# A change to a kernel

A Trainium2 kernel in raw Bass. Each change is traced through the code before it is run; then its result is given, and at the end why.

## The inputs

From the reference program:

~~~python
D_MODEL = 1024
BATCH = 1
SEQ = 512
DEPTH = 2
GRID_W = 64
CTX_LEN = 256
MIX_WIDTH = D_MODEL
F_GROUPS = 4
F_CH = MIX_WIDTH // 2 // F_GROUPS
F_WIDTH = F_GROUPS * F_CH
H_DIFF = 4
DH = MIX_WIDTH // 2 // H_DIFF // 2
DV = 2 * DH
QK_WIDTH = H_DIFF * 2 * DH
ATT_WIDTH = H_DIFF * DV
F0 = 0
Q0 = F0 + F_WIDTH
K0 = Q0 + QK_WIDTH
V0 = K0 + QK_WIDTH
G0 = V0 + ATT_WIDTH
EVEN_IN = G0 + MIX_WIDTH
CONV_WIDTH = MIX_WIDTH
CONV_K = 3
ODD_IN = 4 * CONV_WIDTH
N_EVEN = (DEPTH + 1) // 2
N_ODD = DEPTH // 2
ROPE_BASE = 10000.0
Q_BLOCK = 128
EPS = 1e-6
ATTN_SCALE = DH ** -0.5
HEAD_DIM = 64
A_HEADS = 8
A_KV = 2
B_HEADS = 8
B_KV = 2
C_HEADS = 16
D_FF = 2816
WINDOW = 128
NA_KH = 8
NA_KW = 16
ROPE_THETA = 10000.0
EVEN_IN_2 = (A_HEADS + 2 * A_KV + B_HEADS + 2 * B_KV) * HEAD_DIM
EVEN_OUT = (A_HEADS + B_HEADS) * HEAD_DIM
ODD_IN_2 = 3 * C_HEADS * HEAD_DIM
ODD_OUT = C_HEADS * HEAD_DIM
NEG_INF = -1e30
_drawn_inputs = setup_inputs
def setup_inputs(seed=0):
    out = dict(first_inputs(seed))
    for name, value in second_inputs(seed + 1).items():
        if name != "x":
            out[name + "_2"] = value
    return out
def setup_inputs(seed=0):
    import zlib
    import numpy as np
    out = dict(_drawn_inputs(seed))
    spreads = {}
    factors = {'even_q_norm': 8.0,
     'even_k_norm': 8.0,
     'even_lambda_q1': 8.0,
     'even_subln': 6.927,
     'mix_norm_2': 2.692,
     'a_q_norm_2': 8.0,
     'a_k_norm_2': 8.0,
     'b_sink_2': 64.0,
     'c_rel_bias_2': 7.107}
    for name, (base, spread) in spreads.items():
        noise = np.random.default_rng([zlib.crc32(name.encode()), seed]).standard_normal(out[name].shape)
        drawn = base * np.exp(spread * noise) if base else spread * noise
        out[name] = __import__('jax').numpy.asarray(drawn.astype(out[name].dtype))
    for name, factor in factors.items():
        out[name] = (out[name] * factor).astype(out[name].dtype)
    return out
~~~

## The kernel

This version passes the check below. Parts that the changes do not touch are left out, as marked.

~~~python
import math
from contextlib import ExitStack
import concourse.bass as bass
from concourse import mybir
import numpy as np
P = 128
F32 = mybir.dt.float32
F32R = mybir.dt.float32r
ALU = mybir.AluOpType
ACT = mybir.ActivationFunctionType
AX = mybir.AxisListType
D = 1024
TOK = 512
CTX = 256
KEYS = TOK + CTX
DH = 64
DFF = 2816
# ... lines 18 to 21 left out
KT = D // P
JT = DFF // P
GW = 8 * P
RAW = 4
SPLIT = 2
# ... lines 27 to 34 left out
RAW0, SPL0 = {}, {}
# ... lines 36 to 68 left out
def build(nc, wstream, vecs, lams, xt, ctxt, cmat, rope, dft, wmask, nmask, nbias, out):
    with ExitStack() as ctx:
        def sb(name, shape, dt=F32):
            return ctx.enter_context(nc.sbuf_tensor(name, shape, dt))
        def sem(name):
            return ctx.enter_context(nc.semaphore(name))
# ... lines 75 to 81 left out
        rt = sb("rt", [P, 4, TOK])
        tb = sb("tb", [P, 8, TOK])
        nb = sb("nb", [P, 5, TOK])
# ... lines 85 to 88 left out
        pb = ctx.enter_context(nc.psum_tensor("pb", [P, 8, 512], F32))
# ... lines 90 to 96 left out
        HA = [area(0, KT, KEYS), area(KT * KEYS, KT, KEYS)]
        DFTN = [[area(14336 + 4096 * m + 2048 * s, 4, TOK) for s in range(2)] for m in range(2)]
        FAB = [[area(22528 + 2048 * b + 1024 * s, 4, 256) for s in range(2)] for b in range(2)]
        FU = [[area(26624 + 1024 * b + 512 * s, 1, TOK)[:, 0, :] for s in range(2)] for b in range(2)]
        DFTC = [area(28672 + 256 * s, 1, 256)[:, 0, :] for s in range(2)]
        KA = [area(14336 + 3072 * s, 4, KEYS) for s in range(2)]
        QA = [area(20480 + 2048 * s, 4, TOK) for s in range(2)]
        VA = [area(24576 + 3072 * s, 6, TOK) for s in range(2)]
        PTA = [area(3072 * s, 6, TOK) for s in range(2)]
        YA = [area(6144 + 4096 * s, KT, TOK) for s in range(2)]
        H = [area(4096 * s, KT, TOK) for s in range(2)]
        A_FFN = [area(8192 + JT * TOK * s, JT, TOK) for s in range(2)]
        YO = [area(8192 + 4096 * s, KT, TOK) for s in range(2)]
        E_Q = [[area(8192 + 6144 * g + 2048 * s, 4, TOK) for s in range(2)] for g in range(2)]
        E_K = [[area(8192 + 6144 * g + 4096 + 512 * s, 1, TOK)[:, 0, :] for s in range(2)] for g in range(2)]
        E_V = [[area(8192 + 6144 * g + 5120 + 512 * s, 4, P) for s in range(2)] for g in range(2)]
        E_PT = [[area(4096 * b + 2048 * s, 4, TOK) for s in range(2)] for b in range(2)]
        Y2 = [area(22528 + 4096 * s, KT, TOK) for s in range(2)]
        O_VY = [area(8192 + 4608 * s, 9, TOK) for s in range(2)]
# ... lines 116 to 119 left out
        O_P = [tb[:, :, :].rearrange("p a b -> p (a b)")[:, 3 * P * i:3 * P * (i + 1)] for i in range(6)]
# ... lines 121 to 126 left out
        C_WIN = tb[:, 3, 0:KT * 14].rearrange("p (k c) -> p k c", k=KT)
        S_BANKS = (4, 5, 0)
        C_BANKS = (4, 5, 3)
        CT_BANKS = (6, 2)
        P_ROWS = (0, 1, 2, 4)
        PASSES = ((0, 0), (0, 1), (1, 0))
        W = (w_hi, w_lo)
# ... lines 134 to 137 left out
        s_group = sem("groups_multiplied")
        s_ada = sem("ada_groups_multiplied")
        s_ev = sem("banks_evacuated")
        s_ld = {n: sem("loaded_" + n) for n in ("vec", "mat", "x", "ctx", "rope", "dft", "dftc", "x2", "wmask", "lams",
# ... lines 142 to 146 left out
        s_dft_hi, s_dft_lo = sem("dft_hi"), sem("dft_lo")
# ... lines 148 to 161 left out
        at = {n: sem("attn_" + n) for n in ("s", "mx", "e", "p", "t", "hi", "lo", "o", "ob", "osq", "oss", "oln", "ors",
                                            "y", "yhi", "ylo")}
# ... lines 164 to 170 left out
        TILE0, tiles = {}, 0
# ... lines 172 to 178 left out
        FFN_NEXT = {"ffn0": "n3", "ffn1": "n5", "ffn2": "n6", "ffn3": "n8"}
        FFN_NUM = {"ffn0": 0, "ffn1": 1, "ffn2": 2, "ffn3": 3}
        LATER = {"n2": ("ffn1_g", 0), "n4": ("ffn2_g", 0), "n5": ("ffn1_g", 8), "n7": ("ffn2_g", 8)}
# ... lines 182 to 219 left out
        def _(pool):
# ... lines 221 to 246 left out
            for seg, groups in SEGMENTS:
                if seg.startswith("ada"):
                    continue
                g0, n0 = RAW0[seg], SPL0[seg]
                if seg == "even2_out":
                    split(g0, n0)
                    split(g0 + 1, n0 + 1)
# ... lines 254 to 265 left out
                    for i in range(2, groups):
                        split(g0 + i, n0 + i)
                    continue
                if seg == "odd2_qk":
                    pool.wait_ge(s_ld["nmask"], 16)
                    pool.wait_ge(ns["lo"], norm0("n6", "lo") + KT)
# ... lines 272 to 275 left out
                    for i in range(3):
                        split(g0 + i, n0 + i)
                    for u in range(64):
                        bias_mask(u)
                        i = (u + 10) // 4
                        if (u + 10) % 4 == 0 and i < groups:
                            split(g0 + i, n0 + i)
                    continue
                for j in range(RAW):
                    split(g0 + j, n0 + j, guard=n0 + j >= SPLIT)
                if groups > RAW:
                    with pool.Fori(1, groups // RAW) as t:
                        for j in range(RAW):
                            split(g0 + j, n0 + j, t)
        @block.tensor
        def _(pe):
            def arrived(n, t=0):
                pe.wait_ge(s_split, t + (n + 1))
            def bank_free(tile_no, t=0):
                if not (isinstance(t, int) and tile_no + t < 4):
                    pe.wait_ge(s_ev, t + (tile_no - 3))
            def group(bank, n, rhs, ready=None, t=0, kn=KT, k0=0, first=True, last=True,
                      middle=None):
                arrived(n, t)
                for k in range(kn):
                    if middle and k == kn // 2:
                        middle()
                    if ready:
                        ready(k0 + k)
                    for i, (a, b) in enumerate(PASSES):
                        mm = pe.matmul(pb[:, bank, :], W[a][:, n % SPLIT, k * P:(k + 1) * P], rhs(b, k0 + k),
# ... lines 307 to 312 stand in the diff
            def h_ready(norm, part="lo"):
                return lambda k: pe.wait_ge(ns[part], norm0(norm, part) + k + 1)
            pe.wait_ge(s_csil, 1)
            for i in range(COUNT["ada0"]):
                pe.wait_ge(s_raw[i % RAW], 16 * (i // RAW + 1))
                q = i // 4
                for kk in range(2):
                    k = 2 * (i % 4) + kk
                    mm = pe.matmul(pb[0:8, 0, :], C_WIN[:, k, 6 - 2 * q:14 - 2 * q],
                                   raw[:, i % RAW, kk * TOK:(kk + 1) * TOK],
                                   start=(i == 0 and kk == 0), stop=(i == COUNT["ada0"] - 1 and kk == 1))
                mm.then_inc(s_ada, 1)
            def turn_rows(n, src, bank):
                for q in range(4):
                    mm = pe.transpose(pb[:, bank, n * q:n * q + n], src[0:n, q * P:(q + 1) * P], ident[0:n, 0:n])
                mm.then_inc(s_turned, 1)
            def ada_group(i):
# ... lines 330 to 332 left out
                for kk in range(2):
                    k = 2 * (i % 4) + kk
                    mm = pe.matmul(pb[0:8, 0, :], c_win[:, k, 7 - q:15 - q],
                                   raw[:, g % RAW, kk * TOK:(kk + 1) * TOK], start=(i == 0 and kk == 0),
                                   stop=(i == COUNT["ada1"] - 1 and kk == 1))
                mm.then_inc(s_ada, 1)
            pe.wait_ge(s_ld["mat"], 16)
            sum_squares("n0")
# ... lines 341 to 350 stand in the diff
                    pe.wait_ge(s_dft_lo, 3)
                for t in range(4):
                    if t % 2 == 0 and g > 0:
                        pe.wait_ge(s_fab_lo, 2 * g - 1 + t // 2)
                    for i, (a, b) in enumerate(PASSES):
                        mm = pe.matmul(pb[:, 4 + t // 2, 256 * (t % 2):256 * (t % 2) + 256],
                                       FU[g % 2][a][:, t * P:(t + 1) * P], DFTC[b], start=(i == 0), stop=(i == 2))
                    if t % 2:
                        mm.then_inc(s_f1, 1)
            def fourier2(g):
# ... lines 361 to 365 left out
                for t in range(4):
                    for part in range(2):
                        for i, (a, b) in enumerate(PASSES):
                            mm = pe.matmul(pb[:, 6, :], FAB[g % 2][a][:, t, part * P:(part + 1) * P],
                                           DFTN[part][b][:, t, :], start=(t == 0 and part == 0 and i == 0),
                                           stop=(t == 3 and part == 1 and i == 2))
                mm.then_inc(s_f2, 1)
            for m in range(6 + 1):
                if m < 4:
                    bank_free(TILE0["fourier"] + m)
                    group(m % 4, SPL0["fourier"] + m, lambda b, k: HA[b][:, k, 0:TOK])
# ... lines 377 to 380 left out
            def qk_extra(c):
# ... lines 382 to 386 left out
                if roped:
                    seg, m = CALLS[c][:2]
                    pe.wait_ge(s_ev, TILE0[seg] + m + 1)
# ... lines 390 to 392 left out
            for m in range(4):
                n = SPL0["k"] + m
                bank_free(TILE0["k"] + m)
                if m >= 2:
                    pe.wait_ge(s_qcx, m - 1)
                pe.wait_ge(s_ev, TILE0["k"] + m - 1 if m >= 2 else TILE0["k"])
                arrived(n)
                for k in range(KT):
# ... lines 401 to 403 left out
                    for i, (a, b) in enumerate(PASSES):
                        w = W[a][:, n % SPLIT, k * P:(k + 1) * P]
                        go, end = k == 0 and i == 0, k == KT - 1 and i == 2
                        pe.matmul(pb[:, m % 4, :], w, HA[b][:, k, 0:TOK], start=go, stop=end)
                        mm = pe.matmul(pb[:, (m + 2) % 4, 0:CTX], w, HA[b][:, k, TOK:KEYS], start=go, stop=end)
                mm.then_inc(s_group, 1)
            for m in range(4):
                bank_free(TILE0["q"] + m)
# ... lines 412 to 418 left out
                group(m % 4, SPL0["q"] + m, lambda b, k: HA[b][:, k, 0:TOK], middle=extras)
            pe.wait_ge(s_ev, TILE0["v"])
            pe.wait_ge(s_qrs, 16)
            for i in range(4):
                n = SPL0["v"] + i
                arrived(n)
                for kk in range(2):
                    k = 2 * i + kk
                    for t in range(6):
                        for q, (a, b) in enumerate(PASSES):
                            mm = pe.matmul(pb[:, t, :], HA[a][:, k, t * P:(t + 1) * P],
                                           W[b][:, n % SPLIT, kk * TOK:(kk + 1) * TOK],
# ... lines 431 to 433 left out
                mm.then_inc(s_group, 1)
            def scores_a(u, m):
# ... lines 436 to 440 left out
                for i, (a, b) in enumerate(PASSES):
                    q = QA[a][rows, h, t * P:(t + 1) * P]
                    pe.matmul(pb[:, 4 + 2 * m, :], q, KA[b][rows, h, 0:TOK], start=(i == 0), stop=(i == 2))
                    mm = pe.matmul(pb[:, 5 + 2 * m, 0:CTX], q, KA[b][rows, h, TOK:KEYS],
                                   start=(i == 0), stop=(i == 2))
                mm.then_inc(at["s"], 1)
            def turn_a(u):
                pe.wait_ge(at["p"], u + 1)
                for half in range(2):
                    if u >= 1:
                        pe.wait_ge(at["lo"], 2 * (u - 1) + half + 1)
                    for c in range(3):
                        k = 3 * half + c
                        mm = pe.transpose(pb[:, 2 + half, c * P:(c + 1) * P],
                                          tb[:, 3 * (u % 2):3 * (u % 2) + 3, :].rearrange("p a b -> p (a b)")
                                          [:, k * P:(k + 1) * P], ident)
                    mm.then_inc(at["t"], 1)
            def values_a(h):
                pe.wait_ge(at["lo"], 8 * (h + 1))
                if h >= 1:
                    pe.wait_ge(at["oln"], h)
                for k in range(6):
                    for i, (a, b) in enumerate(PASSES):
                        mm = pe.matmul(pb[:, 1, :], VA[a][:, k, h * P:(h + 1) * P], PTA[b][:, k, :],
                                       start=(k == 0 and i == 0), stop=(k == 5 and i == 2))
                mm.then_inc(at["o"], 1)
            def out_sums_a(h):
                pe.wait_ge(at["osq"], h + 1)
                pe.matmul(pb[:, 1, :], ones, nb[:, 1, :], start=True, stop=True).then_inc(at["oss"], 1)
            pe.wait_ge(s_vlo, 2)
            pe.wait_ge(s_qlo, 12)
            for u in range(19):
# ... lines 473 to 475 left out
                if u == 0:
                    pe.wait_ge(s_ev, TILE0["even_out"])
# ... lines 478 to 482 left out
                if 1 <= u <= 16:
                    turn_a(u - 1)
                if u < 16:
                    ada_group(2 * u + 1)
                if u % 4 == 2 and u >= 6:
# ... lines 488 to 518 stand in the diff
                        for c in range(3):
# ... lines 520 to 526 stand in the diff
                bank_free(tile_no)
                def extras():
                    if 1 <= m <= 6:
                        qk_extra(12 + m - 1)
                    if m >= 9:
                        qk_extra(18 + m - 9)
                group(m % 4, SPL0["even2"] + m, lambda b, k: H[b][:, k, :], h_ready("n3") if m == 0 else None,
                      middle=extras)
                if m in (7, 8):
                    pe.wait_ge(s_ev, tile_no)
                    for t in range(4):
                        mm = pe.transpose(pb[:, m - 3, t * P:(t + 1) * P], tb[:, m - 1, t * P:(t + 1) * P], ident)
                    mm.then_inc(s_vt, 1)
# ... lines 540 to 542 left out
            def scores_b(u):
# ... lines 544 to 547 left out
                lo, hi = (0, 4) if g == 0 else (chunks_of(j)[0], chunks_of(j)[-1] + 1)
                for q, (a, b) in enumerate(PASSES):
                    mm = pe.matmul(pb[:, S_BANKS[u % 3], 0:(hi - lo) * P], E_Q[g][a][rows, i, j * P:(j + 1) * P],
                                   E_K[g][b][rows, lo * P:hi * P], start=(q == 0), stop=(q == 2))
                mm.then_inc(bt["s"], 1)
            def turn_b(u):
                g, i, s, j = unit_b(u)
                pe.wait_ge(bt["p"], u + 1)
                if u >= 2:
                    pe.wait_ge(bt["lo"], u - 1)
                n = 4 if g == 0 else len(chunks_of(j))
                for c in range(n):
                    mm = pe.transpose(pb[:, 6 + u % 2, c * P:(c + 1) * P], tb[:, P_ROWS[u % 4], c * P:(c + 1) * P],
                                      ident)
                mm.then_inc(bt["t"], 1)
            GLOBAL = [(k, 0, 4) for k in range(4)]
            BANDED = [(1, 0, 4), (0, 0, 2), (2, 1, 4), (3, 2, 4)]
            def values_b(n):
                head, c = divmod(n, 4)
                g = head // 8
                if c == 0:
                    pe.wait_ge(bt["lo"], 4 * head + 4)
                    if head >= 2:
                        pe.wait_ge(bt["ylo"], head - 1)
# ... lines 572 to 574 left out
                for q, (a, b) in enumerate(PASSES):
                    mm = pe.matmul(pb[:, 2 + head % 2, q0 * P:q1 * P], E_V[g][a][:, k, :],
                                   E_PT[head % 2][b][:, k, q0 * P:q1 * P],
                                   start=(c == 0 and q == 0), stop=(c == 3 and q == 2))
                if c == 3:
                    mm.then_inc(bt["o"], 1)
            pe.wait_ge(s_ev, TILE0["even2"] + 12)
# ... lines 582 to 587 left out
                    turn_b(u - 3)
                if u >= 7:
                    values_b(u - 7)
            for m in range(8):
                bank_free(TILE0["even2_out"] + m)
                if m == 2:
# ... lines 594 to 605 stand in the diff
                    for kk in range(2):
                        k = 2 * i + kk
                        if half == 0:
# ... lines 609 to 615 stand in the diff
            def scores_c(u):
                h, j = divmod(u, 4)
                if u >= 3:
                    pe.wait_ge(ct["mx"], u - 2)
                pe.wait_ge(s_ev, TILE0["odd2_qk"] + 2 * (h // 2) + 2)
                rows = slice(64 * (h % 2), 64 * (h % 2) + 64)
                lo, hi = chunks_of(j)[0], chunks_of(j)[-1] + 1
                qq, kk = O_QK[(h // 2) % 2]
                for i, (a, b) in enumerate(PASSES):
                    mm = pe.matmul(pb[:, C_BANKS[u % 3], 0:(hi - lo) * P], qq[a][rows, j * P:(j + 1) * P],
                                   kk[b][rows, lo * P:hi * P], start=(i == 0), stop=(i == 2))
                mm.then_inc(ct["s"], 1)
            def turn_c(u):
                pe.wait_ge(ct["p"], u + 1)
                if u >= 2:
                    pe.wait_ge(ct["lo"], u - 1)
                for c in range(len(chunks_of(u % 4))):
                    mm = pe.transpose(pb[:, CT_BANKS[u % 2], c * P:(c + 1) * P], O_P[u % 6][:, c * P:(c + 1) * P],
                                      ident)
                mm.then_inc(ct["t"], 1)
            def values_c(n):
                h, c = divmod(n, 4)
                if c == 0:
                    pe.wait_ge(ct["lo"], 4 * h + 4)
                    if h >= 1:
                        pe.wait_ge(ct["ylo"], h)
# ... lines 642 to 644 left out
                for i, (a, b) in enumerate(PASSES):
                    mm = pe.matmul(pb[:, 7, q0 * P:q1 * P], O_VY[a][:, h // 2 + 1, k * P:(k + 1) * P],
                                   O_PT[h % 2][b][:, (3 * k + q0) * P:(3 * k + q1) * P],
                                   start=(c == 0 and i == 0), stop=(c == 3 and i == 2))
                if c == 3:
                    mm.then_inc(ct["o"], 1)
# ... lines 651 to 657 stand in the diff
                        mm = pe.matmul(pb[:, m % 2, :], W[a][:, m % SPLIT, k * P:(k + 1) * P], H[b][:, k, :],
                                       start=(k == 0 and i == 0), stop=(k == KT - 1 and i == 2))
                if piece == 3:
                    mm.then_inc(s_group, 1)
            assert SPL0["odd2_qk"] % SPLIT == 0
            for n in range(9):
# ... lines 664 to 668 left out
                    turn_c(u - 3)
                if u + 9 < 64:
                    qk_piece(u + 9)
                if u >= 7:
                    values_c(u - 7)
            for m in range(8):
# ... lines 675 to 681 stand in the diff
            act.dma_start(vec[:, :], vecs).then_inc(s_ld["vec"], 16)
# ... lines 683 to 689 stand in the diff
                act.activation(sq[k % 2][:, 0:n], src, ACT.Square).then_inc(ns["sq"], 1)
            def norm_rstd(norm, bank=7, n=TOK, dst=rstd):
                act.wait_ge(ns["ss"], norm0(norm, "ss") + 1)
                if norm == "n0c":
                    act.wait_ge(ns["rs"], norm0(norm, "rs"))
                act.activation(sd[:, 0:n], pb[:, bank, 0:n], ACT.Ln, scale=1.0 / D, bias=eps_col)\
                    .then_inc(ns["ln"], 1)
                act.wait_ge(ns["ln"], norm0(norm, "ln") + 1)
                act.activation(dst[:, 0:n], sd[:, 0:n], ACT.Exp, scale=-0.5).then_inc(ns["rs"], 1)
            def norm_hi(norm, k, dst, t_in, shift=None):
                act.wait_ge(ns["t"], norm0(norm, "t") + k + 1)
                if shift is None:
                    act.activation(dst, t_in, ACT.Copy).then_inc(ns["hi"], 1)
                else:
                    act.activation(dst, t_in, ACT.Identity, bias=shift).then_inc(ns["hi"], 1)
            eps_col = tiny[:, 0:1]
            act.wait_ge(s_ld["vec"], 16)
# ... lines 707 to 713 left out
            act.wait_ge(s_ld["x"], 16)
            for k in range(KT):
                norm_square("n0", k, x[:, k, :])
            act.wait_ge(s_ld["ctx"], 16)
            act.wait_ge(ns["ss"], norm0("n0", "ss") + 1)
# ... lines 719 to 722 left out
            norm_rstd("n0")
            norm_rstd("n0c", 6, CTX, sq[0])
            act.wait_ge(s_ada, COUNT["ada0"])
            act.activation(tb[0:8, 2, :], pb[0:8, 0, :], ACT.Copy).then_inc(s_row, 1)
            for k in range(KT):
# ... lines 728 to 744 stand in the diff
                    act.wait_ge(s_group, SPL0["fourier"] + m + 1)
                    if m >= 2:
                        act.wait_ge(s_f1, 2 * (m - 1))
                    act.activation(FU[m % 2][0], pb[:, m % 4, :], ACT.Copy).then_inc(s_fu_hi, 1)
                if 1 <= m < 5:
                    g = m - 1
                    for half in range(2):
                        act.wait_ge(s_f1, 2 * g + half + 1)
                        if g >= 2:
                            act.wait_ge(s_f2, g - 1)
                        act.activation(FAB[g % 2][0][:, 2 * half:2 * half + 2, :].rearrange("p a b -> p (a b)"),
                                       pb[:, 4 + half, :], ACT.Copy).then_inc(s_fab_hi, 1)
# ... lines 757 to 759 left out
            def qk_rest(c, dst):
                _, _, gain, _, roped, n = CALLS[c]
                if gain is not None:
# ... lines 763 to 766 left out
                    act.activation(nb[:, 4, 0:n], sd[:, 0:n], ACT.Exp, scale=-0.5).then_inc(s_qrs, 1)
                act.wait_ge(s_qm, c + 1)
                act.activation(dst, tb[:, 4, 0:n], ACT.Copy).then_inc(s_qhi, 1)
            act.wait_ge(s_f2, 4)
            act.dma_start(tb[:, 7, 0:256], lams).then_inc(s_ld["lams"], 16)
            for m in range(4):
                act.wait_ge(s_group, SPL0["k"] + m + 1)
# ... lines 774 to 777 left out
            for m in range(4):
                act.wait_ge(s_group, SPL0["q"] + m + 1)
                qk_square(8 + m, m % 4)
                qk_rest(8 + m, QA[0][:, m, :])
            for t in (4, 5, 0, 1, 2, 3):
                act.wait_ge(s_group, SPL0["v"] + 4)
                act.activation(VA[0][:, t, :], pb[:, t, :], ACT.Copy).then_inc(s_vhi, 1)
# ... lines 785 to 788 left out
            for m in range(4):
                act.wait_ge(s_group, SPL0["v"] + 4)
                act.activation(YA[0][:, m, :], x[:, m, :], ACT.Copy).then_inc(at["yhi"], 1)
            for u in range(19):
                if u == 17:
                    act.wait_ge(s_ada, COUNT["ada0"] + COUNT["ada1"])
                    act.activation(tb[0:8, 7, :], pb[0:8, 0, :], ACT.Copy).then_inc(s_row, 1)
# ... lines 796 to 805 left out
                if 1 <= u <= 16:
# ... lines 807 to 809 left out
                    for half in range(2):
                        act.wait_ge(at["t"], 2 * v + half + 1)
                        act.activation(PTA[0][:, 3 * half:3 * half + 3, (v % 4) * P:(v % 4) * P + P],
# ... lines 813 to 842 left out
            def hi_tiles(norm, shift=None, permute=False):
                for k in range(KT):
                    act.wait_ge(ns["t"], norm0(norm, "t") + k + 1)
                    dst, src = H[0][:, k, :], tb[:, k % 2, :]
                    if permute:
                        dst, src = col_order(dst), by_column(src)
# ... lines 849 to 854 left out
            hi_tiles("n1", 56)
# ... lines 856 to 862 left out
            def ffn(name):
                t0, i, nxt = TILE0[name], FFN_NUM[name], FFN_NEXT[name]
                with act.Fori(0, JT // 2) as t:
                    for j in range(2):
                        act.wait_ge(s_ev, t * 4 + (t0 + 2 * j + 1))
                        act.activation(tb[:, 2 + j, :], tb[:, j, :], ACT.Silu).then_inc(ft["s"], 1)
                        act.wait_ge(ft["a"], t * 2 + (JT * i + j + 1))
                        act.activation(tile(A_FFN[0], t * 2 + j), tb[:, 6 + j, :], ACT.Copy)\
                            .then_inc(ft["ahi"], 1)
                act.preload_act_table_set(LN_EXP)
                tail(nxt, t0 + 44)
# ... lines 874 to 879 left out
            for m in range(12):
                if m not in (6, 7):
                    act.wait_ge(s_group, SPL0["even2"] + m + 1)
# ... lines 883 to 886 left out
                if m in (8, 9):
                    act.wait_ge(s_vt, m - 7)
                    act.activation(E_V[m - 8][0].rearrange("p a b -> p (a b)"), pb[:, m - 4, :], ACT.Copy)\
                        .then_inc(s_vhi, 1)
            act.wait_ge(s_qlo, 22)
            act.dma_start(tb[:, 3, 0:3 * P], wmask).then_inc(s_ld["wmask"], 16)
            for u in range(64 + 7):
                if 3 <= u < 67:
# ... lines 895 to 900 left out
                    act.activation(E_PT[head % 2][0][:, c0:c0 + cs, j * P:(j + 1) * P],
                                   pb[:, 6 + v % 2, 0:cs * P].rearrange("p (a b) -> p a b", a=cs),
                                   ACT.Copy).then_inc(bt["hi"], 1)
# ... lines 904 to 917 left out
                if u >= 7 and (u - 7) % 4 == 3:
# ... lines 919 to 922 left out
                    act.activation(Y2[0][rows, 4 * g + i, :], pb[rows, 2 + head % 2, :], ACT.Copy)\
                        .then_inc(bt["yhi"], 1)
            tail("n4", TILE0["even2_out"])
            act.dma_start(rt[:, 0:3, :].rearrange("p a b -> p (a b)")[:, 0:1280], nmask)\
                .then_inc(s_ld["nmask"], 16)
            ffn("ffn1")
            ffn("ffn2")
            hi_tiles("n6", permute=True)
            for half in range(2):
# ... lines 932 to 938 stand in the diff
                act.dma_start(rt[:, 2:4, :].rearrange("p a b -> p (a b)")[:, 256 + 384 * b:640 + 384 * b],
                              nbias[h]).then_inc(s_nb[b], 16)
            def qk_hi(m):
                i, w = divmod(m, 2)
                if i >= 2:
                    act.wait_ge(ct["s"], 8 * (i - 1))
                act.wait_ge(s_group, SPL0["odd2_qk"] + m + 1)
                act.activation(O_QK[i % 2][w][0], pb[:, m % 2, :], ACT.Copy, scale=SCALE if w == 0 else 1.0)\
# ... lines 947 to 951 left out
            for u in range(64 + 7):
                if u % 4 == 3 and (u + 5) // 4 < 16:
                    qk_hi((u + 5) // 4)
                if 3 <= u < 67:
# ... lines 956 to 962 left out
                    act.activation(pt_tiles(v, 0), pb[:, CT_BANKS[v % 2], 0:cs * P]
                                   .rearrange("p (a b) -> p a b", a=cs), ACT.Copy).then_inc(ct["hi"], 1)
# ... lines 965 to 972 left out
                if u >= 7 and (u - 7) % 4 == 3:
# ... lines 974 to 976 left out
                    act.activation(O_VY[0][rows, h // 2, :], pb[rows, 7, :], ACT.Copy).then_inc(ct["yhi"], 1)
            tail("n7", TILE0["odd2_out"])
# ... lines 979 to 984 left out
        def _(dve):
# ... lines 986 to 1001 left out
            dve.wait_ge(s_ld["x"], 16)
            for k in range(KT):
                norm_add("n0", k)
            dve.wait_ge(ns["ss"], norm0("n0", "ss") + 1)
# ... lines 1006 to 1030 left out
                    dve.tensor_tensor(dst_lo, t_buf, dst_hi, ALU.subtract).then_inc(ns["lo"], 1)
# ... lines 1032 to 1059 left out
            for m in range(6):
# ... lines 1061 to 1066 left out
                if 1 <= m < 5:
                    g = m - 1
                    for half in range(2):
                        dve.wait_ge(s_fab_hi, 2 * g + half + 1)
                        dst = [FAB[g % 2][s][:, 2 * half:2 * half + 2, :].rearrange("p a b -> p (a b)")
# ... lines 1072 to 1202 left out
            def norm_tiles(norm, scale, shift=None, permute=False):
                dve.wait_ge(ns["rs"], norm0(norm, "rs") + 1)
                for k in range(KT + 1):
                    if k < KT:
                        norm_now(norm, k, x[:, k, :], rstd, scale(k), tb[:, k % 2, :])
                    if k >= 1:
                        q = k - 1
                        lo, hi, t_in = H[1][:, q, :], H[0][:, q, :].bitcast(F32), tb[:, q % 2, :]
                        if permute:
                            lo, hi, t_in = col_order(lo), col_order(hi), by_column(t_in)
                        norm_lo(norm, q, lo, hi, t_in, None if shift is None else shift(q))
            tail("n1", "even_out", 1, SPL0["even_out"], TILE0["even_out"], lambda m: par[:, 48 + m:49 + m])
            norm_tiles("n1", lambda k: par[:, 64 + k:65 + k], lambda k: par[:, 56 + k:57 + k])
# ... lines 1216 to 1220 left out
            with dve.Fori(0, 8) as t:
# ... lines 1222 to 1226 left out
                n0, t0 = SPL0["odd_in"], TILE0["odd_in"]
# ... lines 1228 to 1248 left out
            def ffn(name, permute=False):
                n0, t0, i = SPL0[name], TILE0[name], FFN_NUM[name]
# ... lines 1251 to 1272 left out
            for m in range(12):
                dve.wait_ge(s_group, SPL0["even2"] + m + 1)
                if m in (6, 7):
                    dve.tensor_copy(tb[:, m, :], pb[:, m % 4, :]).then_inc(s_ev, 1)
                else:
                    qk_gain(c, m % 4)
                    qk_done(c, TILE0["even2"] + m + 1, *dest[m])
# ... lines 1280 to 1286 left out
            for u in range(64 + 7):
                if u < 64:
# ... lines 1289 to 1294 left out
                    else:
                        cs = chunks_of(j)
                        n, first = P * len(cs), (cs[0] - j + 1) * P
                        if u == 32:
                            dve.wait_ge(s_ld["wmask"], 16)
# ... lines 1300 to 1315 left out
                if 3 <= u < 67:
# ... lines 1317 to 1319 left out
                    dst = [E_PT[head % 2][s][:, c0:c0 + cs, j * P:(j + 1) * P] for s in range(2)]
                    dve.wait_ge(bt["hi"], v + 1)
                    dve.tensor_tensor(dst[1], pb[:, 6 + v % 2, 0:cs * P].rearrange("p (a b) -> p a b", a=cs),
                                      dst[0].bitcast(F32), ALU.subtract).then_inc(bt["lo"], 1)
                if u >= 7 and (u - 7) % 4 == 3:
# ... lines 1325 to 1328 left out
                    dve.tensor_tensor(Y2[1][rows, 4 * g + i, :], pb[rows, 2 + head % 2, :],
                                      Y2[0][rows, 4 * g + i, :].bitcast(F32), ALU.subtract)\
                        .then_inc(bt["ylo"], 1)
            tail("n4", "even2_out", 1, SPL0["even2_out"], TILE0["even2_out"], lambda m: 1.0)
            ffn("ffn1")
            ffn("ffn2")
            norm_tiles("n6", lambda k: vcol("mix_g", 8 + k), permute=True)
            for half in range(2):
# ... lines 1337 to 1343 stand in the diff
                dve.wait_ge(ct["qk_hi"], m + 1)
                dve.scalar_tensor_tensor(O_QK[i % 2][w][1], pb[:, m % 2, :], SCALE if w == 0 else 1.0,
                                         O_QK[i % 2][w][0].bitcast(F32), ALU.mult, ALU.subtract)\
                    .then_inc(s_ev, 1)
            qk_lo(0)
            qk_lo(1)
            for u in range(64 + 7):
# ... lines 1351 to 1369 left out
                if 3 <= u < 67:
# ... lines 1371 to 1373 left out
                    dve.tensor_tensor(pt_tiles(v, 1), pb[:, CT_BANKS[v % 2], 0:cs * P]
                                      .rearrange("p (a b) -> p a b", a=cs), pt_tiles(v, 0).bitcast(F32),
                                      ALU.subtract).then_inc(ct["lo"], 1)
                if u >= 7 and (u - 7) % 4 == 3:
# ... lines 1378 to 1380 left out
                    dve.tensor_tensor(O_VY[1][rows, h // 2, :], pb[rows, 7, :], O_VY[0][rows, h // 2, :].bitcast(F32),
                                      ALU.subtract).then_inc(ct["ylo"], 1)
            tail("n7", "odd2_out", 1, SPL0["odd2_out"], TILE0["odd2_out"], lambda m: 1.0, permute=True)
# ... lines 1384 to 1388 left out
def constants():
# ... lines 1390 to 1392 left out
    def rotation(half):
        m = np.zeros((P, P), f)
        for i in range(P):
            if i % (2 * half) < half:
                m[i + half, i] = -1.0
            else:
                m[i - half, i] = 1.0
# ... lines 1400 to 1402 left out
    half = DH // 2
    inv_a = (f(10000.0) ** (-np.arange(0, half, 2, dtype=f) / f(half))).astype(f)
# ... lines 1405 to 1410 left out
    rope = np.stack([np.cos(ang_a), np.sin(ang_a), np.cos(ang_1), np.sin(ang_1)], 1).astype(f)
    n = np.outer(np.arange(TOK), np.arange(TOK)) % TOK * (2 * np.pi / TOK)
    c = np.outer(np.arange(P), np.arange(P)) % P * (2 * np.pi / P)
    norm = 1.0 / math.sqrt(TOK * P)
    over_n = [(m * norm).reshape(4, P, TOK).transpose(1, 0, 2).reshape(P, 4 * TOK) for m in (np.cos(n), -np.sin(n))]
    dft = np.concatenate(over_n + [np.cos(c), np.sin(c)], 1).astype(f)
# ... lines 1417 to 1425 left out
def kernel(**inputs):
# ... lines 1427 to 1490 left out
    cmat, rope, dft, wmask, nmask = constants()
# ... lines 1492 to 1503 left out
~~~

## The check

Each version is built for the chip and then run in the instruction-level simulator with its race detector on. The run must end, and the outputs must be finite and agree with the reference within bounds. A version can fail by a data race, a semaphore race, a deadlock, NaN or inf, wrong values, a read of memory that it has not written, or a refusal by the build. The simulator fills memory that was never written with NaN and refuses most reads of bytes that still belong to an earlier tile. The race detector takes semaphore waits and drains, with what follows from them, as order. Queue order serves between TensorE's matmuls and transposes, except in the row-tile case below; on another engine it does not order a compute instruction's write after an earlier compute instruction's read, whatever the distance. It also counts as data races, when nothing orders them, two engines on one PSUM bank and 32-partition quadrant, reads included; two matmuls from different row tiles of one tiling mode into one bank and quadrant; and two Pool instructions in which different Q7 cores both read or both write the same 16 partitions, the cores being counted from each operand's start partition. A wait on an engine's compute instruction covers its earlier compute instructions. Most reads of SBUF or PSUM bytes last written under another tensor's name are refused, padding included.

## Change 1, to the kernel above

~~~diff
--- before.py
+++ after.py
@@ -307,6 +307,18 @@
                                        start=(first and k == 0 and i == 0),
                                        stop=(last and k == kn - 1 and i == 2))
                 mm.then_inc(s_group, 1)
+            def two_groups(tile_no, n, rhs, ready):
+                for i in range(2):
+                    bank_free(tile_no + i)
+                    arrived(n + i)
+                for k in range(KT):
+                    ready(k)
+                    for i in range(2):
+                        for q, (a, b) in enumerate(PASSES):
+                            mm = pe.matmul(pb[:, i, :], W[a][:, (n + i) % SPLIT, k * P:(k + 1) * P], rhs(b, k),
+                                           start=(k == 0 and q == 0), stop=(k == KT - 1 and q == 2))
+                        if k == KT - 1:
+                            mm.then_inc(s_group, 1)
             def sum_squares(norm, bank=7, n=TOK):
                 pe.wait_ge(ns["acc"], norm0(norm, "acc") + KT)
                 pe.matmul(pb[:, bank, 0:n], ones, acc[:, 0:n], start=True, stop=True).then_inc(ns["ss"], 1)
@@ -341,10 +353,10 @@
             sum_squares("n0c", 6, CTX)
             pe.wait_ge(s_row, 1)
             turn_rows(8, tb[:, 2, :], 4)
-            for m in range(8):
+            two_groups(TILE0["gate_in"], SPL0["gate_in"], lambda b, k: HA[b][:, k, 0:TOK], h_ready("n0"))
+            for m in range(2, 8):
                 bank_free(TILE0["gate_in"] + m)
-                group(m % 4, SPL0["gate_in"] + m, lambda b, k: HA[b][:, k, 0:TOK],
-                      h_ready("n0") if m == 0 else None)
+                group(m % 4, SPL0["gate_in"] + m, lambda b, k: HA[b][:, k, 0:TOK])
             def fourier1(g):
                 pe.wait_ge(s_ev, TILE0["fourier"] + g + 1)
                 if g == 0:
@@ -488,31 +500,35 @@
                     out_sums_a((u - 6) // 4)
             pe.wait_ge(s_row, 2)
             turn_rows(8, tb[:, 7, :], 7)
-            for m in range(8):
+            pe.wait_ge(at["oln"], 4)
+            two_groups(TILE0["even_out"], SPL0["even_out"], lambda b, k: YA[b][:, k, :],
+                       lambda k: pe.wait_ge(at["ylo"], k + 1))
+            for m in range(2, 8):
                 bank_free(TILE0["even_out"] + m)
-                if m == 1:
-                    pe.wait_ge(at["oln"], 4)
-                if m == 2:
-                    pe.wait_ge(at["lo"], 32)
-                group(m % 4, SPL0["even_out"] + m, lambda b, k: YA[b][:, k, :],
-                      (lambda k: pe.wait_ge(at["ylo"], k + 1)) if m == 0 else None)
+                group(m % 4, SPL0["even_out"] + m, lambda b, k: YA[b][:, k, :])
             sum_squares("n1")
-            with pe.Fori(0, 8) as t:
+            two_groups(TILE0["odd_in"], SPL0["odd_in"], lambda b, k: H[b][:, k, :], h_ready("n1"))
+            for j in (2, 3):
+                bank_free(TILE0["odd_in"] + j)
+                group(j, SPL0["odd_in"] + j, lambda b, k: H[b][:, k, :])
+            with pe.Fori(1, 8) as t:
                 for j in range(4):
                     bank_free(TILE0["odd_in"] + j, t * 4)
-                    group(j, SPL0["odd_in"] + j, lambda b, k: H[b][:, k, :],
-                          h_ready("n1") if j == 0 else None, t * 4)
+                    group(j, SPL0["odd_in"] + j, lambda b, k: H[b][:, k, :], None, t * 4)
             for m in range(8):
                 bank_free(TILE0["odd_out"] + m)
                 group(m % 4, SPL0["odd_out"] + m, lambda b, k: YO[b][:, k, :],
                       (lambda k: pe.wait_ge(ht["ylo"], k + 1)) if m == 0 else None)
-            sum_squares("n2")
             def ffn(name):
                 n0, t0, norm, i = SPL0[name], TILE0[name], FFN_X[name], FFN_NUM[name]
-                with pe.Fori(0, JT // 2) as t:
+                for j in range(4):
+                    bank_free(t0 + j)
+                    group(j, n0 + j, lambda b, k: H[b][:, k, :], h_ready(norm) if j == 0 else None,
+                          middle=(lambda: sum_squares(norm)) if j == 0 else None)
+                with pe.Fori(1, JT // 2) as t:
                     for j in range(4):
                         bank_free(t0 + j, t * 4)
-                        group(j, n0 + j, lambda b, k: H[b][:, k, :], h_ready(norm) if j == 0 else None, t * 4)
+                        group(j, n0 + j, lambda b, k: H[b][:, k, :], None, t * 4)
                 with pe.Fori(0, 2) as t:
                     for m in range(4):
                         bank_free(t0 + 44 + m, t * 4)
@@ -520,7 +536,8 @@
                             pe.wait_ge(ft["alo"], JT * i + min(8 * c + 8, JT))
                             group(m, n0 + 44 + 3 * m + c, lambda b, k: A_FFN[b][:, k, :], None, t * 12,
                                   kn=min(8, JT - 8 * c), k0=8 * c, first=(c == 0), last=(c == 2))
-                sum_squares(FFN_NEXT[name])
+                if FFN_NEXT[name] not in LATER:
+                    sum_squares(FFN_NEXT[name])
             ffn("ffn0")
             for m in range(12):
                 tile_no = TILE0["even2"] + m
@@ -594,12 +611,10 @@
                     pe.wait_ge(bt["ylo"], 16)
                 group(m % 4, SPL0["even2_out"] + m, lambda b, k: Y2[b][:, k, :],
                       (lambda k: pe.wait_ge(bt["ylo"], 2 * k + 2)) if m == 0 else None)
-            sum_squares("n4")
             ffn("ffn1")
             ffn("ffn2")
             for half in range(2):
-                for t in range(4):
-                    bank_free(TILE0["odd2_v"] + 4 * half + t)
+                pe.wait_ge(s_ev, TILE0["odd2_v"])
                 for i in range(4):
                     n = SPL0["odd2_v"] + 4 * half + i
                     arrived(n)
@@ -609,7 +624,7 @@
                             pe.wait_ge(ns["lo"], norm0("n6", "lo") + k + 1)
                         for t in range(4):
                             for q, (a, b) in enumerate(PASSES):
-                                mm = pe.matmul(pb[:, t, :], H[a][:, k, t * P:(t + 1) * P],
+                                mm = pe.matmul(pb[:, 4 * half + t, :], H[a][:, k, t * P:(t + 1) * P],
                                                W[b][:, n % SPLIT, kk * TOK:(kk + 1) * TOK],
                                                start=(k == 0 and q == 0), stop=(k == KT - 1 and q == 2))
                     mm.then_inc(s_group, 1)
@@ -651,7 +666,7 @@
             def qk_piece(n):
                 m, piece = divmod(n, 4)
                 if piece == 0:
-                    pe.wait_ge(s_ev, TILE0["odd2_qk"] + max(m - 1, 0))
+                    pe.wait_ge(s_ev, TILE0["odd2_qk"] + (m - 1 if m > 1 else -4))
                     arrived(SPL0["odd2_qk"] + m)
                 for k in (2 * piece, 2 * piece + 1):
                     for i, (a, b) in enumerate(PASSES):
@@ -675,7 +690,6 @@
                 bank_free(TILE0["odd2_out"] + m)
                 group(m % 4, SPL0["odd2_out"] + m, lambda b, k: O_VY[b][:, k, :],
                       (lambda k: pe.wait_ge(ct["ylo"], 2 * k + 2)) if m == 0 else None)
-            sum_squares("n7")
             ffn("ffn3")
         @block.scalar
         def _(act):
@@ -683,7 +697,6 @@
             act.dma_start(x[:, :, :], xt).then_inc(s_ld["x"], 16)
             act.dma_start(tb[:, 4:8, :].rearrange("p a b -> p (a b)"), ctxt).then_inc(s_ld["ctx"], 16)
             act.dma_start(mat[:, :, :], cmat).then_inc(s_ld["mat"], 16)
-            act.dma_start(rt[:, :, :], rope).then_inc(s_ld["rope"], 16)
             def norm_square(norm, k, src, n=TOK):
                 if k >= 2:
                     act.wait_ge(ns["acc"], norm0(norm, "acc") + k - 1)
@@ -728,17 +741,20 @@
                 norm_hi("n0", k, HA[0][:, k, 0:TOK], tb[:, k % 2, :], par[:, 32 + k:33 + k])
             for k in range(KT):
                 norm_hi("n0c", k, HA[0][:, k, TOK:KEYS], tb[:, 2 + k % 2, 0:CTX], par[:, 40 + k:41 + k])
+            act.dma_start(rt[:, :, :], rope).then_inc(s_ld["rope"], 16)
             act.wait_ge(ns["lo"], norm0("n0c", "lo") + 8)
             act.dma_start(nb[:, 0, 0:256], dft[:, 4096:4352]).then_inc(s_ld["dftc"], 16)
             act.dma_start(tb[:, :, :].rearrange("p a b -> p (a b)"), dft[:, 0:4096]).then_inc(s_ld["dft"], 16)
-            act.wait_ge(s_ld["dftc"], 16)
-            act.activation(DFTC[0], nb[:, 0, 0:256], ACT.Copy).then_inc(s_dft_hi, 1)
-            act.wait_ge(s_ld["dft"], 16)
-            for i in range(2):
-                act.activation(DFTN[i][0], tb[:, 4 * i:4 * i + 4, :], ACT.Copy).then_inc(s_dft_hi, 1)
             for m in range(8):
                 act.wait_ge(s_group, SPL0["gate_in"] + m + 1)
                 act.activation(x[:, m, :], pb[:, m % 4, :], ACT.Silu).then_inc(s_ev, 1)
+                if m == 3:
+                    act.wait_ge(s_ld["dftc"], 16)
+                    act.activation(DFTC[0], nb[:, 0, 0:256], ACT.Copy).then_inc(s_dft_hi, 1)
+                if m in (4, 5):
+                    act.wait_ge(s_ld["dft"], 16)
+                    act.activation(DFTN[m - 4][0], tb[:, 4 * (m - 4):4 * (m - 4) + 4, :], ACT.Copy)\
+                        .then_inc(s_dft_hi, 1)
             act.preload_act_table_set(LN_EXP)
             for m in range(6):
                 if m < 4:
@@ -932,7 +948,7 @@
                 for t in range(4):
                     act.wait_ge(s_group, SPL0["odd2_v"] + 4 * half + 4)
                     act.activation(O_VY[0][:, 4 * half + 1:4 * half + 5, t * P:(t + 1) * P],
-                                   pb[:, t, :].rearrange("p (a b) -> p a b", a=4), ACT.Copy)\
+                                   pb[:, 4 * half + t, :].rearrange("p (a b) -> p a b", a=4), ACT.Copy)\
                         .then_inc(s_vhi, 1)
             def load_bias(h):
                 b = h % 2
@@ -1337,7 +1353,7 @@
                 for t in range(4):
                     dve.wait_ge(s_vhi, 8 + 4 * half + t + 1)
                     dst = [O_VY[s][:, 4 * half + 1:4 * half + 5, t * P:(t + 1) * P] for s in range(2)]
-                    dve.tensor_tensor(dst[1], pb[:, t, :].rearrange("p (a b) -> p a b", a=4),
+                    dve.tensor_tensor(dst[1], pb[:, 4 * half + t, :].rearrange("p (a b) -> p a b", a=4),
                                       dst[0].bitcast(F32), ALU.subtract).then_inc(s_ev, 1)
             def qk_lo(m):
                 i, w = divmod(m, 2)
~~~

### Trace

1. Hunks in order.
 - PE gains `two_groups`: banks 0 and 1, both split slots, `s_split`, `s_ev`, `s_group`.
 - gate_in: tiles 0 and 1 go through it, then tiles 2 to 7.
 - even_out: the same; the `at["oln"]` wait moves ahead of tile 0 and `at["lo"], 32` goes. odd_in: first trip peeled. `sum_squares("n2")` removed; `ffn` peels its first trip and calls `sum_squares(norm)` in the middle of group 0 (bank 7, `acc`, `ns["ss"]`).
 - End of `ffn`: sum only if the next norm is not in `LATER`. The n4 and n7 sums are removed.
 - odd2_v: banks `4 * half + t` on PE, ACT and DVE; one `s_ev` wait per half.
 - `qk_piece`: the wait for m = 0, 1 becomes T-4.
 - ACT: rope DMA moved later; DFTC and DFTN copies moved into the gate_in loop.

2. Can `two_groups` starve on `arrived(n + 1)` before group n runs? `SPLIT = 2`, so n and n+1 sit in different slots. Slot (n+1)%2 was last read by group n-1, already issued and signalled. For gate_in the first two splits are unguarded (`guard=n0 + j >= SPLIT`). Splitting n+1 does not need group n, so there is no cycle. Group n+2 needs slot n%2, released by the increment at k=7, i=0.

3. `s_group` in `two_groups`: at k=7, after q=2 of i=0, `mm.then_inc(s_group, 1)` fires for bank 0, then again after i=1 for bank 1. That is two increments in tile order. The Trainium skill's TensorE page says matmuls complete in program order, so count n+1 means bank 0 is complete. Each accumulation has its own bank, with start at k=0, q=0, so neither clears the other's written bits.

4. gate_in banks. Bank 0 held the ada0 row; ACT copies it out with `s_row`, and PE waits `s_row, 1` before `turn_rows`. Bank 1 has no earlier printed writer. `h_ready("n0")` at k waits for lo tile k, and count 1 appears only after `ready(7)`, so ACT's `x[:, m, :]` overwrite still follows every n0 tile.

5. even_out. Bank 1 was last written by `out_sums_a(3)` at u=18 and read by the Ln that raises `oln`. The moved wait for 4 precedes both groups, and its producer `out_sums_a(3)` is already issued, so no cycle arises. Is bank 2 or 3 exposed by dropping `at["lo"], 32`? `values_a(3)` begins with `pe.wait_ge(at["lo"], 8 * (h + 1))`, which is 32. Its call line is left out, but `oln` 4 follows from its output. Thus DVE's last reads of banks 2 and 3 are ordered before tile 2. Bank 0's ada1 row is covered by `s_row, 2`.

6. odd_in. Tiles 0 and 1 wait `s_ev` at T-3 and T-2, releasing even_out tiles 4 and 5 from banks 0 and 1. Tiles 2 and 3 follow. `Fori(1, 8)` with t*4 gives tiles 4 to 31: 32 in all, against DVE's 0..8 loop by four. Slot parity of `n0 + j` is unchanged because 4 is a multiple of 2.

7. The moved sum, ffn0. `group` calls `middle` at k=4, before `ready(4)`, after waits for lo tiles 0 to 3 of n2. If lo tile 0 needed `rstd`, ss would wait on lo and lo on ss: a deadlock. Does it? Norms n1 and n6 have `norm_tiles`, which waits `ns["rs"]`; DVE's `tail("n4", ...)` is followed directly by `ffn("ffn1")`, and ACT has no `hi_tiles("n4")`. So H is produced inside `tail` for these norms. `LATER` names exactly n2, n4, n5, n7, each with an FFN gain, which fits gain now and 1/rms at evacuation. The tail bodies and the DVE ffn body are left out, so this is not proved line by line, but nothing printed makes those tiles wait for ss.

8. Does each norm get one sum? n2 is summed in ffn0, n4 in ffn1, n5 in ffn2 and n7 in ffn3 (`FFN_X` is left out; these are the norms that precede each ffn). `FFN_NEXT` gives n3, n5, n6, n8; only n5 is in `LATER` and is skipped at the end of ffn1. No sum is doubled or lost, and the order of `ns["ss"]` stays n2, n3, n4, n5, n6, n7, n8.

9. Bank and buffer safety of the middle sum. It writes bank 7 while group 0 accumulates in bank 0; different banks have separate zero regions. `acc` is read by PE before group 0 signals `s_group`; DVE rewrites `acc` in the next tail, after ffn groups that it waited for, so the read is ordered. The wait for eight `acc` counts needs only tiles whose groups PE already issued. In ffn2, tile 0 into bank 0 waits `s_ev` at t0-3, and each k waits its own H tile.

10. ffn trip counts: j = 0..3 peeled, then t = 1..10, giving 44 groups as before. The second Fori starts at n0+44 unchanged. `bank_free` and `arrived` receive t*4 as before.

11. odd2_v. Half 0 waits `s_ev` at T_v, equal to the largest old wait (t=3: T_v+3-3). Half 1 takes banks 4 to 7 with no more evacuation. Banks 4, 5 and 6 last served scores and `turn_b`; their readers precede `bt["ylo"], 16`, on which PE waited in even2_out. Bank 7 last held the n6 sum, read by Ln before rs, before t, before lo; half 0 waits all eight n6 lo tiles. ACT and DVE index the same `4 * half + t`, and DVE follows ACT through `s_vhi` at 8+4*half+t+1. No pair shares a bank unordered.

12. `qk_piece`, banks m%2. T-4 with eight v tiles just before T means half 0 is evacuated, so banks 0 and 1 are free while half 1 drains from 4 to 7. At m=2 the wait is T+1, tile 0 evacuated; the last trip, m=15, waits T+14 for tile 13. `scores_c` in banks 4, 5, 3 waits at least T+2, past all v tiles. Banks 6, 2 and 7 come later still. The lines filling `TILE0` are left out, but the old code's wait at T for m=0 fits v directly before qk.

13. Rope DMA. It follows the n0c hi tiles. The first printed rt consumers are roped q/k calls, after gate_in and fourier. No printed PE or ACT line before it waits on rope; the DVE rope wait is left out. The load writes rt once, before any printed write to it.

14. DFT copies. ACT at m=3 waits `s_group` for gate tile 4, which needs no DFT data, then the `dftc` load. At m=4 and 5, `DFTN[0]` and `DFTN[1]` follow, so `s_dft_hi` still counts DFTC, DFTN0, DFTN1. PE waits `s_dft_lo, 3` only in `fourier1(0)`. Gate banks are released by ACT itself, so the loop does not wait on DVE. The next printed write of tb is the lams DMA after `s_f2, 4`, which follows those reads. Copy writes DFTN at 14336 and up, clear of HA, which ends at 12288.

15. Weighing. Every traced access has a closing wait. The riskiest PSUM access is half 1 of odd2_v in banks 4 to 7, closed by `bt["ylo"], 16` and the n6 lo waits. The remaining doubt is step 7, whose tail lines are left out. The forecast is a pass.

Verdict before the run: it passes the check (chance of passing: 83 in 100).

### Result

The version passed the check.

## Why change 1 passed

A near version failed with a data race:

~~~text
PsumBankConflict: PSUM bank conflict (core 0): Activation READ(pb) and the earlier PE WRITE(pb) both use PSUM bank 7, partitions 0-31, and nothing orders them: the earlier instruction is PE instruction #9685 and engine Activation is only synchronized with PE instructions through #9672.
Prior Instruction I-9095 :  PE Matmult wait:S[norm_acc]>=72 out=[dt.float32@pb_set+3584:[[4096, 128], [1, 512]]] in=[dt.float32@nb_set+1024:[[2560, 128], [1, 512]], dt.float32@mat_set+128:[[640, 128], [1, 128]]] start_tensor_calc=True stop_tensor_calc=True tile_size=(128, 128) tile_position=(0, 0)  update:S[norm_ss]++1
[cut]
~~~

From that version to this one:

~~~diff
--- before.py
+++ after.py
@@ -691,5 +691,4 @@
                 group(m % 4, SPL0["odd2_out"] + m, lambda b, k: O_VY[b][:, k, :],
                       (lambda k: pe.wait_ge(ct["ylo"], 2 * k + 2)) if m == 0 else None)
-            sum_squares("n7")
             ffn("ffn3")
         @block.scalar
~~~

The easiest place to break is the move of `sum_squares(norm)` into group 0 of `ffn`: each moved norm must lose its old call. Change 1 deletes the calls for n2, n4 and n7, and `if FFN_NEXT[name] not in LATER:` drops the one for n5. Bank 7 then has one producer per norm, and ACT's Ln follows it through `act.wait_ge(ns["ss"], norm0(norm, "ss") + 1)`.

The near version differs only in keeping `sum_squares("n7")` before `ffn("ffn3")`. The first call meets ACT's `ss` wait, so ACT may read bank 7 while the middle call writes it again. The message shows an ACT read against an unordered PE write of bank 7. That matmul waits `norm_acc` at 72, which is nine norms of eight, n0, n0c and n1 to n7. ACT is synchronized through PE #9672 and the write is #9685, 13 later: twelve matmuls for k = 0 to 3, then the sum. That #9672 is the kept call is likely; the message does not name it.

The deciding rule is in the message: two engines on one PSUM bank with nothing ordering them. The Trainium skill's PSUM page likewise wants the bank guarded by a semaphore.

On a chip. No chip run of this version is shown, and a pass in the simulator leaves that open.

The trace in hindsight. The forecast was right. Step 8 decided it: "No sum is doubled or lost" is the property that the near version breaks, at n7. Step 14 has one slip: "waits `s_group` for gate tile 4" should be tile 3 counted from 0, since m = 3 waits for `SPL0["gate_in"] + 4`; its conclusion stands. Step 7 rested on the left-out `tail` and DVE `ffn` bodies, and the clean end of the run settles that the middle sum does not deadlock. Step 8 guessed `FFN_X`; the 72 in the message supports n7 for ffn3. Steps 12 and 13 left the `TILE0` filling and the DVE rope wait open; the run settles them for the simulator.

To carry over. When a matmul that feeds a semaphore-guarded PSUM bank is moved into a shared helper, list every old call and check that each norm keeps exactly one. A surplus call meets the reader's wait early and, where no wait of the writing engine covers that read, leaves the second write unordered with the read.
